# A change to a kernel

A Trainium2 kernel in raw Bass. Each change is traced through the code before it is run; then its result is given, and at the end why.

## The inputs

From the reference program:

~~~python
D_MODEL = 1024
BATCH = 1
SEQ = 256
DEPTH = 2
D_FF = 2816
CHUNK = 128
A_GROUPS = 8
A_GROUP_DIM = 128
A_WIDTH = A_GROUPS * A_GROUP_DIM
B_HEAD_DIM = 64
B_WIDTH = D_MODEL
B_HEADS = B_WIDTH // B_HEAD_DIM
DECAY_LORA = 64
AAA_LORA = 64
MV_LORA = 32
GATE_WIDTH = 2 * D_MODEL
SHIFT_WIDTH_FIRST = 3 * B_WIDTH + DECAY_LORA + AAA_LORA
SHIFT_WIDTH_REST = SHIFT_WIDTH_FIRST + MV_LORA
IN_WIDTH_FIRST = GATE_WIDTH + 2 * A_WIDTH + SHIFT_WIDTH_FIRST
IN_WIDTH_REST = GATE_WIDTH + 2 * A_WIDTH + SHIFT_WIDTH_REST
NORM_EPS = 1e-6
LN_EPS = 1e-5
GN_EPS = 64e-5
_first_inputs = first_inputs
_narrow_inputs = first_inputs
GRID_W = 64
CTX_LEN = 256
N_MIXERS = 3
HEAD_DIM = 64
ROPE_BASE = 10000.0
ROPE_PAIRS_PER_AXIS = HEAD_DIM // 4
Q_BLOCK = 128
NEG_INF = -1e30
DIFF_HEADS = D_MODEL // (2 * HEAD_DIM)
NA_HEADS = D_MODEL // HEAD_DIM
NA_KH_MAX = 8
NA_KW = 16
SWA_HEADS = D_MODEL // HEAD_DIM
SWA_KV_HEADS = SWA_HEADS // 4
SWA_WINDOW = 128
CONV_W = 3
def setup_inputs(seed=0):
    out = dict(first_inputs(seed))
    for name, value in second_inputs(seed + 1).items():
        if name != "x":
            out[name + "_2"] = value
    return out
def setup_inputs(seed=0):
    import zlib
    import numpy as np
    out = dict(_drawn_inputs(seed))
    spreads = {}
    factors = {'ada_b_2': 2.918,
     'norm_mix_2': 5.543,
     'ffn_conv_b_2': 7.887,
     'a_subln_2': 5.155,
     'b_rpb_2': 4.207}
    for name, (base, spread) in spreads.items():
        noise = np.random.default_rng([zlib.crc32(name.encode()), seed]).standard_normal(out[name].shape)
        drawn = base * np.exp(spread * noise) if base else spread * noise
        out[name] = __import__('jax').numpy.asarray(drawn.astype(out[name].dtype))
    for name, factor in factors.items():
        out[name] = (out[name] * factor).astype(out[name].dtype)
    return out
~~~

## The kernel

This version passes the check below. Parts that the changes do not touch are left out, as marked.

~~~python
from contextlib import ExitStack, contextmanager
import numpy as np
import concourse.bass as bass
from concourse import mybir
F32 = mybir.dt.float32
F32R = mybir.dt.float32r
ACT = mybir.ActivationFunctionType
ALU = mybir.AluOpType
AX = mybir.AxisListType
P = 128
D = 1024
T = 256
# ... lines 13 to 18 left out
CHUNK = 64
# ... lines 20 to 129 left out
    def next(self, view, k=1):
        if self.i is None:
            self.base[view] = self.base.get(view, 0) + k
            return self.base[view]
        self.local[view] = self.local.get(view, 0) + k
        return self.i * self.per[view] + (self.base.get(view, 0) + self.local[view])
# ... lines 136 to 144 left out
def build(nc, wstream, wada, vecs, cols, consts, x_in, ctx_in, mus, lora, lort, wst, convw, cc, lam,
          toe, rope, out, mod_scr, vfirst_scr):
    ctx = ExitStack()
    with ctx:
# ... lines 149 to 168 left out
        SS = sb("SS", [P, 32])
        RS = sb("RS", [P, 32])
        ST = sb("ST", [P, 64])
        RN = ST[:, 60:62]
        BN = sb("BN", [P, NT, HEADS])
        GAM = sb("GAM", [P, 32])
        MODC = sb("MODC", [P, 2, 4, KT, 2])
        MODS = sb("MODS", [P, 2, 2, KT, 2])
        CB = sb("CB", [P, KT, 32])
        GT = sb("GT", [P, 2, 2, 2, KT])
        arena = ring + (place["at"] - ring + 511) // 512 * 512
        KB = 1024
        def ar(name, kib, shape, dt=F32):
            return sb(name, shape, dt, at=arena + int(kib * KB))
        FT_hi, FT_lo = ar("FT_hi", 8, [P, FT, T], F32R), ar("FT_lo", 30, [P, FT, T], F32R)
        HID = ar("HID", 52, [P, 2, NT, 256])
        XN = ar("XN", 56, [P, NT, D])
        BC = ar("BC", 64, [P, 2, D])
        TF = ar("TF", 72, [P, 2, 512])
        HB_hi, HB_lo = ar("HB_hi", 78, [P, KT, T], F32R), ar("HB_lo", 86, [P, KT, T], F32R)
        R, K, V = ar("R", 0, [P, NT, D]), ar("K", 8, [P, NT, D]), ar("V", 16, [P, NT, D])
        KK, AA = ar("KK", 24, [P, NT, D]), ar("AA", 32, [P, NT, D])
        T1 = ar("T1", 40, [P, NT, D])
        LOR = ar("LOR", 48, [P, NT, 160])
        LORT = ar("LORT", 50, [P, 3, T])
        WA = ar("WA", 56, [P, 2, D])
        MU = ar("MU", 72, [P, SHIFT[1]])
        PREV = ar("PREV", 85, [P, 2, NT, 512])
        DIF = ar("DIF", 40, [P, NT, 512])
        ADAS = ar("ADAS", 89, [P, 2, 512])
        EX = ar("EX", 56, [P, 2, D])
        BP = ar("BP", 72, [P, NT, D])
        GTT = ar("GTT", 77, [CHUNK, P])
        CC_IN, CC = ar("CC_IN", 93, [P, 2 * KT]), ar("CC", 93.5, [P, 2 * KT])
        ABTS = ar("ABT0", 64, [P, 4, 4, P]), ar("ABT1", 80, [P, 4, 4, P])
        LG = ar("LG", 72, [P, 8, 256])
        XX, TM = ar("XX", 40, [P, 8, 2, CHUNK]), ar("TM", 44, [P, 8, CHUNK])
        PM, U = ar("PM", 46, [P, 2, 4, CHUNK]), ar("U", 48, [P, 2, 4, CHUNK])
        S, SG, ST_NEW = (ar(n, at, [P, 4, CHUNK]) for n, at in (("S", 50), ("SG", 52), ("ST_NEW", 53)))
        VA, UA = ar("VA", 8, [P, NT, D]), ar("UA", 16, [P, NT, D])
        MERG, GATE_A, GATE_B = (ar(n, at, [P, NT, D]) for n, at in (("MERG", 24), ("GATE_A", 32), ("GATE_B", 40)))
        WST = ar("WST", 48, [P, 8, P])
        SQ = ar("SQ", 56, [P, NT, D])
        XC = ar("XC", 0, [P, NT, D])
        QTX, QTC = ar("QTX", 8, [P, KT, T]), ar("QTC", 16, [P, KT, T])
        KTT = ar("KTT", 24, [P, KT, 2 * T])
        VV = ar("VV", 40, [P, 4, D])
        PR, PRB = ar("PR", 76, [P, 2, 2, 512]), ar("PRB", 72, [P, 2, 2, 512])
        AT = ar("AT", 84, [P, 2, 512])
        SC = ar("SC", 0, [P, 2, 2, 512])
        BIAS = ar("BIAS", 16, [P, 7, T])
        ROPE = ar("ROPE", 76, [P, 2, NT, 64])
        LAMB = ar("LAMB", 92, [P, 4, HD])
        QK = ar("QK", 64, [P, 512])
        SQH = ar("SQH", 72, [P, 2, 512])
        RB = ar("RB", 62, [P, 2, T])
        JUNK = ar("JUNK", 52, [P, D])
        DIAG = ar("DIAG", 60, [P, NT, P])
        RB_X, DIAG_X = ar("RB_X", 8, [P, T]), ar("DIAG_X", 9, [P, NT, P])
        US = ar("US", 52, [P, 2, NT, 512])
        CV = ar("CV", 76, [P, 2, 4, T])
        HV = ar("HV", 84, [P, 2, 2, T])
        CW = ar("CW", 88, [P, 4, 2 * FT])
        ACC = [ctx.enter_context(nc.psum_tensor(f"ACC{i}", [P, NT, 512], F32)) for i in range(2)]
        TPP = ctx.enter_context(nc.psum_tensor("TP", [P, 2, 512], F32))
        TP = [TPP[:, i, :] for i in range(2)]
        MM = ctx.enter_context(nc.psum_tensor("MM", [P, 2, 512], F32))
        M = [MM[:, i, :] for i in range(2)]
        A4 = [ACC[0][:, 0, :], ACC[0][:, 1, :], ACC[1][:, 0, :], ACC[1][:, 1, :]]
        MOD_BANK, SUM_BANK = (TP[0], A4[0], A4[1]), (A4[1], A4[0], A4[1])
        Y_ = A4[2:4]
        INV = (ACC[1], TPP)
        names = ["land0", "land1", "ada_land0", "ada_land1", "ada_land2", "ada_land3",
                 "ada_land4", "ada_land5", "ada_land6", "ada_land7", "ada_used", "ada_copied", "ada_sum", "gt_ready", "gt_copied", "bc0", "bc1", "kk_ready", "keys_ready", "kk_summed", "v_ready", "rk_land", "hi_ready", "lo_ready",
                 "unit_done", "acc_ready", "acc_free0", "acc_free1", "tp_ready", "tp_free0", "tp_free1",
                 "tf_ready", "hi_feat", "feat_ready", "xn_ready", "ss_ready", "rs_ready", "sil_ready",
                 "hid_ready", "bc_free", "phase_done", "p_ready", "mix_done", "shift0", "shift1", "zero_ready",
                 "mu_land", "mu_rest", "lora_tanh", "lora_tr", "sig_ready", "vsig_ready", "asig_ready",
                 "gn_done", "r_done", "bonus_ready", "merge_done", "res_ready", "x_half", "sq_ready", "sq_free", "diag_ready", "norm_ready",
# ... lines 248 to 254 stand in the diff
                 "o_ready", "o_copied", "o_free", "sc_free", "bias0", "bias1", "bias2", "bias_ready",
                 "bias_free", "u_copy", "x_rest", "table_land", "quarter_ready", "cv_ready", "cv_conv", "sg_ready", "hv_ready", "out_ready",
                 "out_land", "half_ready"]
        sem = {n: ctx.enter_context(nc.semaphore(n)) for n in names}
        block = ctx.enter_context(nc.Block())
        column_table = cols
        def row(v):
            return vecs[v:v + 1, :].broadcast_to([P, D])
        def whole(t):
            return t[:, :, :].rearrange("p t n -> p (t n)")
        def heads(t):
            return t[:, :, :].rearrange("p t (h d) -> p (t h) d", d=HD)
        def shifted(l, n):
            if n == 1:
                return LOR[:, :, 0:SHIFT[l] - 3 * D], SHIFT[l] - 3 * D, 3 * D
            n = max(n, 1)
            half = (n - 1) % 2
            return (R, K, V)[(n - 1) // 2][:, :, 512 * half:512 * half + 512], 512, 512 * (n - 1)
        def arrival(u):
            return raw[:, u % RAW, :], f"land{u % RAW}"
        CHUNKS = (slice(0, CHUNK), slice(CHUNK, 2 * CHUNK))
        def side(ch, n):
            return CHUNKS[ch ^ n % 2]
        def place(n, at=0):
            return slice(at + CHUNK * (n // 2), at + CHUNK * (n // 2) + CHUNK)
        def four(t):
            return t.rearrange("p (n x) -> p n x", x=CHUNK)
        def head(g, n):
            return slice(512 * g + HD * n, 512 * g + HD * n + HD)
        EACH = [[(s, q, hp) for q in range(NT) for hp in range(8)] for s in range(2)]
        ORDER = [0, 0, 1, 0, 1] * 5 + [0] + [1] * 6
        PAIR_TURNS = [EACH[s][ORDER[:n].count(s)] for n, s in enumerate(ORDER)]
        OWN_LAST = 25
        QUADS = [n for n, turn in enumerate(PAIR_TURNS) if turn[2] % 4 == 3]
        ROOT_AT, SCALE_AT, TURN_AT = OWN_LAST + 2, OWN_LAST + 3, OWN_LAST + 4
        def head_out(s, t, k, n=1):
            if s:
                return QTC[:, k:k + n, P * t:P * t + P]
            return XN[:, t, P * k:P * k + n * P].rearrange("p (h n) -> p h n", n=P)
        def turn_column(n):
            s, q, hp = PAIR_TURNS[n]
            return 16 * s + 8 * q + hp
        def bias_rows(n, r):
            q, hp = n // 8, n % 8
            dy = 3 - (2 * q + r)
            return (BIAS[64 * r:64 * r + 64, 2 * (n % 3):2 * (n % 3) + 2, :],
                    toe[hp, :, :, dy:dy + 4, :].rearrange("q h k c -> q h (k c)"))
        def ident(n=P):
            return K_[0:n, C_ID:C_ID + n]
        def diag_of(s, first):
            return DIAG_X if first and s == 0 else DIAG
        def rates_of(s, first):
            return RB_X[:, :] if first and s == 0 else RB[:, s, :]
        @block.sync
        def _(eng):
            x_rows = x_in.rearrange("a (t p) d -> p (a t) d", p=P)
            for u, name in enumerate(("x_land", "x_rest")):
                half = slice(512 * u, 512 * u + 512)
                eng.dma_start(X[:, :, half], x_rows[:, :, half]).then_inc(sem[name], 16)
                eng.dma_start(raw[:, u, :], wstream[u]).then_inc(sem[f"land{u}"], 16)
            def narrow(l):
                for u in low_rank_units(l):
                    eng.wait_ge(sem["lo_ready"], u + 1 - RAW)
                    eng.dma_start(raw[:, u % RAW, 0:unit_width(u)], wstream[u][:, 0:unit_width(u)]) \
                        .then_inc(sem[f"land{u % RAW}"], 16)
            def stream(a, b):
                for u in range(a, a + a % RAW):
                    eng.wait_ge(sem["lo_ready"], u + 1 - RAW)
                    eng.dma_start(raw[:, u % RAW, :], wstream[u]).then_inc(sem[f"land{u % RAW}"], 16)
                with eng.Fori((a + 1) // RAW, b // RAW) as i:
                    for s in range(RAW):
                        eng.wait_ge(sem["lo_ready"], i * RAW + (s + 1 - RAW))
                        eng.dma_start(raw[:, s, :], wstream[bass.ds(i * RAW + s, 1), :, :]
                                      .rearrange("a p n -> p (a n)")).then_inc(sem[f"land{s}"], 16)
                for u in range(b // RAW * RAW, b):
                    eng.wait_ge(sem["lo_ready"], u + 1 - RAW)
                    eng.dma_start(raw[:, u % RAW, :], wstream[u]).then_inc(sem[f"land{u % RAW}"], 16)
            landed = [0] * ADA_SLOTS
            def modulation(l):
# ... lines 334 to 373 left out
        def _(pe):
# ... lines 375 to 522 left out
            def turn(src, n, dst=None, k0=0):
                pe.wait_ge(sem[f"tp_free{st['tp'] % 2}"], c.next(f"tp_free{st['tp'] % 2}"))
                bank = TP[st["tp"] % 2]
# ... lines 526 to 580 left out
            def mixer(l):
# ... lines 582 to 589 left out
                bank = TP[st["tp"] % 2]
# ... lines 591 to 628 left out
                sums(1, C_TRIX)
                for t in range(NT):
                    for q in range(KT):
                        last = mm(M[0][:, 4 * q + 2 * t:4 * q + 2 * t + 2], T1[:, t, P * q:P * q + P],
                                  K_[:, C_CHUNK:C_CHUNK + 2], start=True, stop=True)
                last.then_inc(sem["gam_ready"], 1)
                mod_units(l, 6, 8)
                sums(1, C_TRI)
                for g in range(2):
                    for t in range(NT):
                        wkv_parallel(l, g, t)
                        wkv_chain(l, g, t)
                pe.drain().then_inc(sem["phase_done"], 1)
                c.next("phase_done", 4)
                if l:
                    pe.transpose(M[0][0:CHUNK, 0:P], GT[:, :, :, :, :].rearrange("p l w s k -> p (l w s k)"),
                                 ident()).then_inc(sem["gt_ready"], 1)
                gate_products(24)
                unit_wide(HA_hi, HA_lo, 1)
                st["b"] += 1
                pe.wait_ge(sem["y_done"], c.next("y_done", 2))
                for j in range(3):
                    block_wide(HA_hi, HA_lo)
                block_wide(HA_hi, HA_lo, between=lambda: half_features(R, "r_done", 0))
                block_wide(HA_hi, HA_lo, between=lambda: half_features(R, None, 1))
                block_wide(HA_hi, HA_lo)
                pe.wait_ge(sem["va_ready"], c.next("va_ready"))
                for t in range(NT):
                    pe.wait_ge(sem[f"acc_free{st['b'] % 2}"], c.next(f"acc_free{st['b'] % 2}"))
                    for g in range(8):
                        last = mm(ACC[st["b"] % 2][:, g // 4, P * (g % 4):P * (g % 4) + P], WST[:, g, :],
                                  VA[:, t, P * g:P * g + P], start=True, stop=True)
                    last.then_inc(sem["acc_ready"], 1)
                    st["b"] += 1
                block_wide(HA_hi, HA_lo)
                block_wide(HB_hi, HB_lo, fresh=True, between=lambda: half_features(VA, "xn_ready", 0))
                block_wide(HB_hi, HB_lo, between=lambda: half_features(VA, None, 1))
                block_wide(HA_hi, HA_lo, fresh=True)
                block_wide(HA_hi, HA_lo, between=lambda: half_features(MERG, "merge_done", 0))
                block_wide(HB_hi, HB_lo, fresh=True, mid=lambda: half_features(MERG, "merge_done", 1))
                block_wide(HB_hi, HB_lo, between=lambda: raw_half(0))
            def mod_units(l, a, b):
                for n in range(a, b):
                    group, k = divmod(n, 8)
                    bank = MOD_BANK[group]
                    pe.wait_ge(sem[f"ada_land{n % ADA_SLOTS}"], c.next(f"ada_land{n % ADA_SLOTS}", 16 * ada_parts(n)))
                    for j in range(4):
                        last = mm(bank[32 * j:32 * j + 32, :], CB[:, k, :],
                                  ADW[:, ada_slot(l, n), 512 * j:512 * j + 512], start=k == 0, stop=k == 7)
                    last.then_inc(sem["ada_used"], 1)
            def gate_products(n):
                a, b = st["gate"], min(st["gate"] + n, 24)
                if a == 0:
                    st["b"] += st["b"] % 2
                    pe.wait_ge(sem["acc_free0"], c.next("acc_free0"))
                    pe.wait_ge(sem["lo_ready"], c.next("lo_ready"))
                s = st["u"] % SPLIT
                for i in range(a, b):
                    k, t, m = i // 6, i // 3 % 2, i % 3
                    last = mm(ACC[0][:, t, :], (HA_hi, HA_hi, HA_lo)[m][:, k, P * t:P * t + P],
                              (w_hi, w_lo, w_hi)[m][:, s, 512 * k:512 * k + 512], start=k == 0 and m == 0, stop=False)
                if b == 24:
                    last.then_inc(sem["unit_done"], 1)
                    st["u"] += 1
                st["gate"] = b % 24
            def mod_sums(l, group):
                pe.wait_ge(sem["ada_copied"], 3 * l + group + 1)
                bank = SUM_BANK[group]
                for f in range(4):
                    at = 32 * group + 8 * f
                    last = mm(bank[:, at:at + 8], ADAS[:, group % 2, P * f:P * f + P],
                              K_[:, C_SEL:C_SEL + 8], start=True, stop=True)
                last.then_inc(sem["ada_sum"], 1)
            def turned_keys(i, p):
                g, t = divmod(i, 2)
                for n, src in enumerate((KK, R, AA, K)):
                    last = pe.transpose(TP[1 - p % 2][:, P * n:P * n + P],
                                        src[:, t, P * (4 * g + p):P * (4 * g + p) + P], ident())
                last.then_inc(sem["turned_ready"], 1)
# ... lines 708 to 721 stand in the diff
                for pair in range(2):
                    if pair:
                        pe.wait_ge(sem["abt_ready"], c.next("abt_ready", 2))
                        pe.wait_ge(sem["lg_ready"], c.next("lg_ready"))
                    for p in (2 * pair, 2 * pair + 1):
                        for b in range(2):
                            at = 256 * (p % 2) + P * b
                            for tok in CHUNKS:
                                for hb, of in enumerate(CHUNKS):
                                    last = mm(M[hb][tok, at:at + P].rearrange("p (a n) -> p a n", a=2),
                                              ABT[of, p, 2 + b, tok], ABT[of, p, 0:2, tok], start=True, stop=True)
                    last.then_inc(sem["gram_ready"], 1)
                    if pair == 0:
                        if i == 0:
                            pe.wait_ge(sem["exp_ready"], c.next("exp_ready", 6))
                        unit = 8 + 4 * i
                        mod_units(l, unit, unit + in_grams)
                        if i == 0:
                            mod_sums(l, 0)
                if (g, t) == (1, 0):
                    mod_sums(l, 1)
                if (g, t) == (1, 1):
                    mod_sums(l, 2)
                for h in range(2):
                    if h:
                        mod_units(l, unit + in_grams, unit + in_grams + behind_turn)
                    pe.wait_ge(sem["xt_ready"], c.next("xt_ready"))
                    if i and h == 0:
                        pe.wait_ge(sem["y_done"], c.next("y_done", 2))
                    for n in range(4):
                        for ch, tok in enumerate(CHUNKS):
                            xt, one = XX[tok, 4 * h + n, 1, :], K_[tok, C_ID64:C_ID64 + CHUNK]
                            mm(INV[h][tok, 0, CHUNK * n:CHUNK * n + CHUNK], xt, one, start=True, stop=True)
                            last = mm(INV[h][CHUNKS[1 - ch], 1, CHUNK * n:CHUNK * n + CHUNK], one, xt,
                                      start=True, stop=True)
                    last.then_inc(sem["u_ready"], 1)
                pe.wait_ge(sem["lg_ready"], c.next("lg_ready"))
                if (g, t) == (1, 0) or l and (g, t) == (0, 1):
                    pe.wait_ge(sem["v_ready"], c.next("v_ready"))
                for n in range(8):
                    for ch, tok in enumerate(CHUNKS):
                        mm(M[n % 2][side(ch, n), place(n)], LG[tok, n, P:P + CHUNK], V[tok, t, head(g, n)],
                           start=n < 2, stop=False)
                for j in range(1, 6):
                    for h in range(2):
                        if i == 3 and j > 1 and h == 0:
                            gate_products(1)
                        pe.wait_ge(sem["x_ready"], c.next("x_ready"))
                        for n in range(4):
                            for ch, tok in enumerate(CHUNKS):
                                last = mm(INV[h][CHUNKS[1 - ch], 0, CHUNK * n:CHUNK * n + CHUNK],
                                          LG[tok, 4 * h + n, 0:CHUNK], XX[tok, 4 * h + n, 0, :], start=True, stop=True)
                        last.then_inc(sem["t_ready"], 1)
                    if i == 3 and j > 1:
                        gate_products(1)
                    if j == 5:
                        pe.wait_ge(sem["tm_ready"], c.next("tm_ready"))
                        for n in range(8):
                            for ch, tok in enumerate(CHUNKS):
                                mm(Y_[n % 2][side(ch, n), place(n)], LG[tok, n, P + CHUNK:P + 2 * CHUNK],
                                   V[tok, t, head(g, n)], start=n < 2, stop=False)
                        pe.wait_ge(sem["tm_ready"], c.next("tm_ready"))
                        for n in range(8):
                            for ch in range(2):
                                across = CHUNKS[1 - ch]
                                last = mm(TP[n % 2][side(ch, n), place(n)], TM[across, n, :], XX[across, n, 1, :],
                                          start=True, stop=True)
                            if n >= 6:
                                last.then_inc(sem["u_ready"], 1)
                        break
                    for h in range(2):
                        pe.wait_ge(sem["tm_ready"], c.next("tm_ready"))
                        for n in range(4):
                            for ch, tok in enumerate(CHUNKS):
                                across = CHUNKS[1 - ch]
                                xt, tm = XX[across, 4 * h + n, 1, :], TM[across, 4 * h + n, :]
                                mm(INV[h][tok, 0, CHUNK * n:CHUNK * n + CHUNK], xt, tm, start=True, stop=True)
                                last = mm(INV[h][across, 1, CHUNK * n:CHUNK * n + CHUNK], tm, xt,
                                          start=True, stop=True)
                        last.then_inc(sem["u_ready"], 1)
                pe.wait_ge(sem["x_ready"], c.next("x_ready", 2))
            def wkv_chain(l, g, t):
# ... lines 804 to 809 stand in the diff
                        if i < 2:
                            mod_units(l, 11 + 4 * i, 12 + 4 * i)
                        if i == 3:
                            gate_products(3)
                        pe.wait_ge(sem["s_done"], c.next("s_done"))
                    for n in range(8):
                        of = CHUNKS[n % 2]
                        last = mm(M[n % 2][side(ch, n), place(n)], ABT[of, n // 2, 0, rows], S[of, n // 2, :],
                                  start=False, stop=True)
                    last.then_inc(sem["pp_ready"], 1)
                    for n in range(8):
                        of = CHUNKS[n % 2]
                        mm(Y_[n % 2][side(ch, n), place(n)], ABT[of, n // 2, 1, rows], S[of, n // 2, :],
                           start=False, stop=False)
                    if ch and i < 3:
                        pe.wait_ge(sem["abt_ready"], c.next("abt_ready", 0) + 1)
                    for n in range(8):
                        p, of = n // 2, CHUNKS[n % 2]
                        mm(TP[ch][of, CHUNK * p:CHUNK * p + CHUNK], K[rows, t, head(g, n)], V[rows, t, head(g, n)],
                           start=p == 0, stop=False)
                    pe.wait_ge(sem["pm_even"], c.next("pm_even"))
                    pe.wait_ge(sem["pm_odd"], c.next("pm_odd"))
                    for n in range(8):
                        half = side(ch, n)
                        last = mm(M[n % 2][rows, place(n, 256)], XX[half, n, 1, :], PM[half, n % 2, n // 2, :],
                                  start=False, stop=True)
                    last.then_inc(sem["uu_ready"], 1)
                    if i < 3:
                        if (i, ch) == (0, 0):
                            pe.wait_ge(sem["keys_ready"], c.next("keys_ready"))
                        turned_keys(i + 1, ch)
                    if i == 3:
                        gate_products(3)
                    pe.wait_ge(sem["u_copied"], c.next("u_copied"))
                    for n in range(8):
                        p, of = n // 2, CHUNKS[n % 2]
                        last = mm(TP[ch][of, CHUNK * p:CHUNK * p + CHUNK], AA[rows, t, head(g, n)], U[rows, n % 2, p, :],
                                  start=False, stop=True)
                    last.then_inc(sem["s_ready"], 1)
                    for n in range(8):
                        last = mm(Y_[n % 2][side(ch, n), place(n)], LG[rows, n, CHUNK:P], U[rows, n % 2, n // 2, :],
                                  start=False, stop=True)
# ... lines 852 to 857 stand in the diff
                    block_wide(*((HB_hi, HB_lo) if s else (HA_hi, HA_lo)), fresh=j in (0, 6),
                               between=first_scores if j + 1 == len(turned) else None)
                    if l and j == 0:
                        normed_features(XC, 1)
                    for _, _, (g, _) in turned[j]:
                        half_features(XN, "q_ready", g // 2)
                    if l == 0 and j in (1, 2):
                        normed_half(X, 0, j - 1, first=True)
            def pair_free(pair):
                pe.wait_ge(sem[f"acc_free{pair}"], c.next(f"acc_free{pair}", 0) + 1)
            def first_scores():
                for b in range(2):
                    pe.wait_ge(sem[f"tp_free{b}"], c.next(f"tp_free{b}", 0) + 1)
                st["z"] = (st["b"] + 1) % 2
                pair_free(st["z"])
                scores(0, 0, 0, 0)
            def scores(n, s, q, hp):
                keys = slice(T, 2 * T) if s else slice(0, 2 * T)
                for hb in range(2):
                    rows = slice(HD * hb, HD * hb + HD)
                    pe.wait_ge(sem["sc_free"], c.next("sc_free"))
                    mm(ACC[(n + st["z"]) % 2][:, hb, 0:keys.stop - keys.start], (QTC if s else QTX)[rows, hp, P * q:P * q + P],
                       KTT[rows, hp, keys], start=True, stop=True).then_inc(sem["sc_ready"], 1)
            def turn_probs(n, s, heads_):
                nk = 2 if s else 4
                for hb in range(heads_):
                    pe.wait_ge(sem["mix_ready"], c.next("mix_ready"))
                    pe.wait_ge(sem[f"tp_free{st['tp'] % 2}"], c.next(f"tp_free{st['tp'] % 2}"))
                    for k in range(nk):
                        last = pe.transpose(TP[st["tp"] % 2][:, P * k:P * k + P],
                                            (PRB if heads_ == 2 else PR)[:, n % 2, hb, P * k:P * k + P], ident())
                    last.then_inc(sem["tp_ready"], 1)
                    st["tp"] += 1
            def values(n, s, hp, heads_):
                nk, w = 2 if s else 4, P // heads_
                pe.wait_ge(sem["o_free"], c.next("o_free"))
                for hb in range(heads_):
                    pe.wait_ge(sem["at_ready"], c.next("at_ready"))
                    for k in range(nk):
                        kt = k if s == 0 else 2 + k
                        last = mm(M[n % 2][:, w * hb:w * hb + w], AT[:, st["at"] % 2, P * k:P * k + P],
                                  VV[:, kt, P * hp + w * hb:P * hp + w * hb + w], start=k == 0, stop=k == nk - 1)
                    st["at"] += 1
                last.then_inc(sem["o_ready"], 1)
            def values_across(n, hp):
                pe.wait_ge(sem["o_free"], c.next("o_free"))
                pe.wait_ge(sem["at_ready"], c.next("at_ready", 2))
                for k in range(4):
                    for hb in range(2):
                        rows = slice(HD * hb, HD * hb + HD)
                        last = mm(M[n % 2][rows, 0:P], VV[:, k, P * hp + HD * hb:P * hp + HD * hb + HD],
                                  AT[:, (st["at"] + hb) % 2, P * k:P * k + P], start=k == 0, stop=k == 3)
                st["at"] += 2
                last.then_inc(sem["o_ready"], 1)
            def head_feature(s, g):
                pe.wait_ge(sem["xn_ready"], c.next("xn_ready"))
                pe.wait_ge(sem[f"tp_free{st['tp'] % 2}"], c.next(f"tp_free{st['tp'] % 2}"))
                for k in range(2):
                    for t in range(NT):
                        last = pe.transpose(TP[st["tp"] % 2][:, (NT * k + t) * P:(NT * k + t + 1) * P],
                                            head_out(s, t, 2 * g + k)[:, 0, :], ident())
                last.then_inc(sem["tp_ready"], 1)
                st["tp"] += 1
            def head_features(s):
                for g in range(KT // 2):
                    head_feature(s, g)
            def attend_pair():
                turn_probs(0, 0, 1)
                pair_free(1 - st["z"])
                scores(1, *PAIR_TURNS[1])
                scores(2, *PAIR_TURNS[2])
                for n in range(1, 33):
                    if n < 30:
                        scores(n + 2, *PAIR_TURNS[n + 2])
                    values(n - 1, PAIR_TURNS[n - 1][0], PAIR_TURNS[n - 1][2], 1)
                    if n < 32:
                        turn_probs(n, PAIR_TURNS[n][0], 1)
                    if n - TURN_AT in (0, 1):
                        for g in (2 * (n - TURN_AT), 2 * (n - TURN_AT) + 1):
# ... lines 937 to 991 left out
        class Side:
# ... lines 993 to 1009 left out
            def bank(self):
                self.tp += 1
                return TP[(self.tp - 1) % 2]
# ... lines 1013 to 1027 left out
        def _(act):
# ... lines 1029 to 1157 left out
            def turned(n, p):
                act.wait_ge(sem["turned_ready"], c.next("turned_ready"))
                act.activation(ABTS[n % 2][:, p, :, :].rearrange("p a n -> p (a n)"), TP[1 - p % 2][:, :], ACT.Copy) \
                    .then_inc(sem["abt_ready"], 1)
            def wkv(l, n, between=None):
# ... lines 1163 to 1175 left out
                for j in range(1, 6):
                    for h in range(2):
# ... lines 1178 to 1182 left out
                        else:
                            act.activation(XX[:, h:8:2, 1, :],
                                           TP[h][:, 0:256].rearrange("p (n x) -> p n x", n=4),
# ... lines 1186 to 1189 left out
                for ch, rows in enumerate(CHUNKS):
                    act.wait_ge(sem["pp_ready"], c.next("pp_ready"))
                    act.activation(PM[rows, 0, :, :], four(M[0][rows, 0:256]), ACT.Copy).then_inc(sem["pm_even"], 1)
                    act.wait_ge(sem["uu_ready"], c.next("uu_ready"))
                    act.activation(U[rows, :, :, :].rearrange("p a n x -> p a (n x)"), MM[rows, :, 256:512], ACT.Copy) \
                        .then_inc(sem["u_copied"], 1)
                    if n < 3:
                        turned(n + 1, ch)
# ... lines 1198 to 1485 left out
        def _(dve):
# ... lines 1487 to 1699 left out
                v = vector()
                tt(KK[:, :, :], K[:, :, :], both(v), ALU.mult).then_inc(sem["kk_ready"], 1)
                dve.drain().then_inc(sem["bc_free"], 1)
                dve.wait_ge(sem["ss_ready"], c.next("ss_ready"))
                dve.tensor_reduce(SS[:, :], heads(AA), AX.X, ALU.add)
                dve.drain().then_inc(sem["kk_summed"], 1)
                rates(32, floor=1e-24)
            def mask(col, n, width=P):
                return K_[:, col:col + width].unsqueeze(1).broadcast_to([P, n, width])
            def mod_columns(l, group):
                dve.wait_ge(sem["ada_sum"], 3 * l + group + 1)
                sums = SUM_BANK[group][:, 32 * group:32 * group + 32] \
                    .rearrange("p (f j s) -> p f j s", f=4, j=4)
                for m in (2 * group, 2 * group + 1):
                    at = G_ADA + 48 * l + 8 * m
                    bias = COL[:, at:at + 8].rearrange("p (a f) -> p f a", f=4).unsqueeze(3).broadcast_to([P, 4, 2, 2])
                    if m in (2, 5):
                        dst = GT[:, l, m // 3, :, :].rearrange("p s (a f) -> p f a s", f=4)
                    else:
                        dst = MODC[:, l, (0, 1, None, 2, 3)[m], :, :].rearrange("p (a f) s -> p f a s", f=4)
                    tt(dst, sums[:, :, 2 * (m % 2):2 * (m % 2) + 2, :], bias, ALU.add)
                dve.drain()
                if group != 1:
                    w = group // 2
                    gain = (G_NMIX, G_NFFN)[w] + 8 * l
                    stt(MODS[:, l, w, :, :], MODC[:, l, 2 * w + 1, :, :], 1.0, per_head(COL[:, gain:gain + 8], KT, 2),
                        ALU.add, ALU.mult)
            def wkv(l, g, t):
                if (g, t) == (0, 0):
                    scaled_keys(1)
                if l and (g, t) == (0, 1):
                    v_residual(slice(1, 2), 0)
                    dve.drain().then_inc(sem["v_ready"], 1)
                if t == 0:
                    dve.drain()
                    dve.memset(S[:, :, :], 0.0)
                    dve.drain().then_inc(sem["s_zero"], 1)
                if (g, t) == (0, 0):
                    scaled_rest(1)
                    dve.drain().then_inc(sem["keys_ready"], 1)
                for h in range(2):
                    dve.wait_ge(sem["gram_ready"], c.next("gram_ready"))
                    for hb in range(2):
                        last = tt(LG[:, 4 * h + hb:4 * h + 4:2, :], M[hb][:, :].rearrange("p (a n) -> p a n", a=2),
                                  mask(C_GRAM, 2, 256), ALU.mult)
                    last.then_inc(sem["lg_ready"], 1)
                    dve.drain()
                    low = LG[:, 4 * h:4 * h + 4, 0:CHUNK]
                    tt(low, low, mask(C_ID64, 4, CHUNK), ALU.add)
                    dve.drain()
                    tt(XX[:, 4 * h:4 * h + 4, 1, :], low, mask(C_PAIR_T, 4, CHUNK), ALU.mult).then_inc(sem["xt_ready"], 1)
                for group in {(0, 1): (0,), (1, 1): (1, 2)}.get((g, t), ()):
                    mod_columns(l, group)
                for j in range(5):
                    for h in range(2):
                        dve.wait_ge(sem["t_ready"], c.next("t_ready"))
                        tt(TM[:, 4 * h:4 * h + 4, :], INV[h][:, 0, 0:256].rearrange("p (n x) -> p n x", n=4),
                           mask(C_LEVEL + CHUNK * j, 4, CHUNK), ALU.mult).then_inc(sem["tm_ready"], 1)
                    if g and j in (2, 3):
                        split(1)
                    if (g, t) == (0, 0) and j < 3:
                        shift_mix(l, 6, (j,))
                        if l == 0 and j == 2:
                            dve.drain().then_inc(sem["v_ready"], 1)
                    if l and (g, t) == (0, 1) and j < 3:
                        v_residual(slice(0, 2), 1, (j,))
                        if j == 2:
                            dve.drain().then_inc(sem["v_ready"], 1)
                    if g == 0 and j >= 3:
                        bonus(l, g, t, j - 3)
                    if g and j in (0, 1, 4):
                        bonus(l, g, t, min(j, 2))
                if g == 0:
                    bonus(l, g, t, 2)
                for ch, rows in enumerate(CHUNKS):
                    at = 16 * g + 2 * t + ch
                    gam = GAM[:, at:at + 13:4].unsqueeze(2).broadcast_to([P, 4, CHUNK])
                    other = CHUNKS[1 - ch]
                    dve.wait_ge(sem["pp_ready"], c.next("pp_ready"))
# ... lines 1779 to 1785 stand in the diff
                    y = four(R[:, t, 512 * g:512 * g + 512])
                    dve.tensor_copy(y[rows, 0:8:2, :], four(Y_[0][rows, 0:256]))
                    dve.tensor_copy(y[rows, 1:8:2, :], four(Y_[1][other, 0:256])).then_inc(sem["y_done"], 1)
                    dve.drain()
            def pass_block():
                e.skip(2, 1)
                split(2)
            def group_norm():
                dve.tensor_reduce(SS[:, :], heads(R), AX.X, ALU.add)
                dve.drain()
                ts(RS[:, :], SS[:, :], -1.0 / HD, None, ALU.mult)
                dve.drain()
                tt(heads(R), heads(R), per_head(RS[:, :], 32, HD), ALU.add)
                dve.drain()
                tt(whole(T1), whole(R), whole(R), ALU.mult)
                dve.drain()
                dve.tensor_reduce(SS[:, :], heads(T1), AX.X, ALU.add)
                dve.drain()
                pass_block()
                rates(32, HD, GN_EPS)
                dve.wait_ge(sem["rs_ready"], c.next("rs_ready"))
                tt(heads(R), heads(R), per_head(RS[:, :], 32, HD), ALU.mult)
                v = vector()
                dve.drain()
                tt(R[:, :, :], R[:, :, :], both(v), ALU.mult)
                dve.drain().then_inc(sem["bc_free"], 1)
                pass_block()
                v = vector()
                tt(R[:, :, :], R[:, :, :], both(v), ALU.add)
                dve.drain().then_inc(sem["bc_free"], 1)
                dve.wait_ge(sem["bonus_ready"], c.next("bonus_ready"))
                tt(whole(R), whole(R), whole(SQ), ALU.add)
                dve.drain().then_inc(sem["gn_done"], 1)
                dve.drain().then_inc(sem["r_done"], 1)
            def mixer(l):
                if l == 0:
                    dve.wait_ge(sem["table_land"], c.next("table_land", 16))
                raw_features(G_MIX + 8 * l, ffn_residual, narrow=True)
                for n in range(7):
                    e.skip(2, 1)
                    if n < 5:
                        split(2)
                    if n == 0:
                        dve.wait_ge(sem["mu_land"], c.next("mu_land", 32))
                    if n == 2:
                        dve.wait_ge(sem["mu_rest"], c.next("mu_rest", 16))
                    if l == 0 and n == 2:
                        lam_factor()
                    if n == 5:
                        unit_keys()
                    if n < 6:
                        shift_mix(l, n)
                e.skip_turns(1)
                prepare(l)
                e.b += 4
                c.next("acc_ready", 4)
                for g in range(2):
                    for t in range(NT):
                        wkv(l, g, t)
                e.b += e.b % 2
                phase()
                group_norm()
                if l:
                    dve.wait_ge(sem["gt_ready"], c.next("gt_ready"))
                    dve.tensor_copy(GTT[:, :], M[0][0:CHUNK, 0:P]).then_inc(sem["gt_copied"], 1)
                dve.wait_ge(sem["wst_land"], c.next("wst_land", 16))
                tt(WST[:, :, :], WST[:, :, :], mask(C_TRIU, 8), ALU.mult)
                pass_block()
                pass_block()
                features_plain(HB_hi, HB_lo, (0,))
                dve.wait_ge(sem["gelu_ready"], c.next("gelu_ready", 2))
                dve.tensor_reduce(ST[:, 0:2], VA[:, :, :], AX.X, ALU.add)
                dve.drain()
                ts(ST[:, 2:4], ST[:, 0:2], -1.0 / D, None, ALU.mult)
                dve.drain()
                for t in range(NT):
                    ts(VA[:, t, :], VA[:, t, :], ST[:, 2 + t:3 + t], None, ALU.add)
                dve.drain().then_inc(sem["res_ready"], 1)
                pass_block()
                dve.wait_ge(sem["ss_ready"], c.next("ss_ready"))
# ... lines 1866 to 2442 left out
~~~

## The check

Each version is built for the chip and then run in the instruction-level simulator with its race detector on. The run must end, and the outputs must be finite and agree with the reference within bounds. A version can fail by a data race, a semaphore race, a deadlock, NaN or inf, wrong values, a read of memory that it has not written, or a refusal by the build. The simulator fills memory that was never written with NaN and refuses most reads of bytes that still belong to an earlier tile.

## Change 1, to the kernel above

~~~diff
--- before.py
+++ after.py
@@ -248,7 +248,7 @@
                  "rb_ready", "rs_pre", "cw_land", "rope_land", "exp_ready",
                  "exp_used", "param_land", "v_stored", "vf_land", "gam_ready", "turned_ready", "abt_ready",
                  "gram_ready", "lg_ready", "xt_ready", "t_ready", "tm_ready", "u_ready", "x_ready", "pp_ready",
-                 "pm_even", "pm_odd", "uu_ready", "u_copied", "s_ready", "y_ready", "s_done", "y_done",
+                 "pm_even", "pm_odd", "uu_ready", "u_copied", "s_ready", "y_ready", "s_done", "st_read", "y_done",
                  "s_zero", "wst_land", "va_ready", "gelu_ready", "gate_ready", "const_land", "x_land",
                  "ctx_land", "cc_land", "cc_ready", "mod_stored", "lam_ready", "lam_exp",
                  "lam_land", "q_ready", "sc_ready", "max_ready", "prob_ready", "mix_ready", "at_ready",
@@ -708,14 +708,14 @@
             def wkv_parallel(l, g, t):
                 i = 2 * g + t
                 ABT = ABTS[i % 2]
-                in_grams, behind_turn = ((2, 1), (2, 1), (3, 1), (4, 0))[i]
+                in_grams, behind_turn = ((1, 2), (1, 2), (2, 2), (2, 2))[i]
                 if i == 0:
                     pe.wait_ge(sem["keys_ready"], c.next("keys_ready"))
                     pe.wait_ge(sem["ada_copied"], 3 * l + 1)
                     turned_keys(i, 0)
                     turned_keys(i, 1)
                 else:
-                    pe.wait_ge(sem["s_done"], c.next("s_done"))
+                    pe.wait_ge(sem["st_read"], c.next("st_read", 2))
                 for p in (2, 3):
                     pe.wait_ge(sem["abt_ready"], c.next("abt_ready"))
                     turned_keys(i, p)
@@ -804,6 +804,8 @@
                 i = 2 * g + t
                 ABT = ABTS[i % 2]
                 for ch, rows in enumerate(CHUNKS):
+                    if i and ch == 0:
+                        pe.wait_ge(sem["s_done"], c.next("s_done"))
                     if t == 0 and ch == 0:
                         pe.wait_ge(sem["s_zero"], c.next("s_zero"))
                     if ch:
@@ -852,6 +854,7 @@
                     last.then_inc(sem["y_ready"], 1)
                 if i == 3:
                     c.next("s_done")
+                    c.next("st_read", 2)
             def project(l):
                 turned = turned_after(l)
                 for j, (s, _, _) in enumerate(projections(l)):
@@ -1779,7 +1782,7 @@
                     dve.tensor_copy(PM[other, 1, :, :], four(M[1][other, 0:256])).then_inc(sem["pm_odd"], 1)
                     tt(SG[:, :, :], S[:, :, :], gam, ALU.mult)
                     dve.wait_ge(sem["s_ready"], c.next("s_ready"))
-                    tt(ST_NEW[:, :, :], four(TP[ch][:, 0:256]), gam, ALU.mult)
+                    tt(ST_NEW[:, :, :], four(TP[ch][:, 0:256]), gam, ALU.mult).then_inc(sem["st_read"], 1)
                     dve.drain()
                     tt(S[:, :, :], ST_NEW[:, :, :], SG[:, :, :], ALU.add).then_inc(sem["s_done"], 1)
                     dve.wait_ge(sem["y_ready"], c.next("y_ready"))
~~~

### Trace

1. The hunks, in order.
 - `names` gains the semaphore `st_read`.
 - In `wkv_parallel`, the `(in_grams, behind_turn)` table changes from (2,1),(2,1),(3,1),(4,0) to (1,2),(1,2),(2,2),(2,2). It sets the position of `mod_units`, which write `MOD_BANK` and increment `ada_used`.
 - The head of `wkv_parallel` for i > 0 waits on `st_read` (2 per block) instead of `s_done`.
 - `wkv_chain` gains an `s_done` wait at ch 0 for i > 0.
 - The end of the chain at i = 3 counts `st_read` by 2.
 - The Vector product that reads `TP[ch]` into `ST_NEW` now increments `st_read`.

2. Counts of `st_read`. Vector makes two increments per block, eight per layer. The PE waits for 2, 4, 6 at i = 1, 2, 3, and `c.next("st_read", 2)` after i = 3 brings the base to 8. In layer 1 the first wait is for 10. Producer and consumer agree.

3. Counts of `s_done`. Block 0: the ch 1 wait takes 1. Block 1: ch 0 takes 2, ch 1 takes 3. Block 3 ends with ch 0 at 6, ch 1 at 7, and the closing `c.next("s_done")` gives 8. Vector supplies 8. These counts close.

4. Does the weaker head wait expose a TP bank? `turned_keys(i, 2)` writes `TP[1]` and `turned_keys(i, 3)` writes `TP[0]`. The Vector reads are `four(TP[ch][:, 0:256])`, and the increment is attached to that reading instruction, so it fires on completion. The second increment covers `TP[1]`, the first `TP[0]`. ScalarE's reads of both banks are covered by the two `abt_ready` waits in `for p in (2, 3)`. This closes.

5. Does `S` lose its order? The parallel part reads no `S`. The first reader is `ABT[of, n // 2, 0, rows], S[of, n // 2, :]` in the chain, after the new `s_done` wait. At i = 2 Vector clears `S`, and `pe.wait_ge(sem["s_zero"], ...)` still stands before the read. This closes.

6. Do the early grams overwrite live data in M? The previous chain waited for `pm_even`, `pm_odd` and `u_copied` at ch 1, which end all reads of `M[0]` and `M[1]`. The Y banks are rewritten only after the `y_done` wait at h = 0. This closes.

7. Modulation units by hand. Block i starts at `unit = 8 + 4 * i`; group is `n // 8`.
 - i = 0: unit 8 in the grams, 9 and 10 behind the turn, 11 in the chain.
 - i = 1: 12; then 13 and 14; 15 in the chain.
 - i = 2: 16, 17; then 18, 19.
 - i = 3: 20, 21; then 22, 23.
 Each unit still occurs once and in order, so the landing counts and `start=k == 0, stop=k == 7` keep their sequence.

8. Does each `mod_sums` still follow its group's last unit? Group 0 (units 0 to 7) ends with `mod_units(l, 6, 8)`, before block 0. Group 1 (8 to 15) ends in chain 1, before `mod_sums(l, 1)` at (1, 0). Both hold.

9. Group 2 covers units 16 to 23. At (g, t) = (1, 1) the PE order is: `mod_units(l, 20, 22)` inside pair 0, the pair 1 grams, then `if (g, t) == (1, 1): mod_sums(l, 2)`, and only afterwards, at `if h:`, `mod_units(l, 22, 24)`. With the old (4, 0) all of 20 to 23 preceded the sums; now 22 and 23 follow them.

10. What does `mod_sums(l, 2)` need? It waits `pe.wait_ge(sem["ada_copied"], 3 * l + group + 1)`, hence 3 in layer 0, and then reads `ADAS[:, 0, ...]`, the copy of group 2's accumulated bank `A4[1]`. That bank is complete only at unit 23 (k = 7). The increments available before the wait leave `ada_used` at 22. The copying code and its wait are left out. A copy of the finished sum has to wait for the eighth unit, 24 in layer 0, and the increments for 23 and 24 sit behind the PE's own wait. Thus PE waits for the copy, the copy waits for PE, and `mod_columns` for groups 1 and 2 waits at `ada_sum` for 3.

11. Could another queue issue the missing units? `mod_units` is PE code, and the PE stream cannot pass its semaphore wait; the Trainium skill's PSUM page says matmuls start and complete in program order. The cycle stands on every schedule. Were the hidden copy not to wait for unit 23, the group would be copied short of two products, giving a race or wrong values instead; the passing order, with all eight units before the sums, fits the full wait.

12. Weighing: the `st_read` split is sound by steps 2 to 6. The fault is the table entry (2, 2) at i = 3, met in layer 0's last block before any output. The forecast is that the PE stalls for ever at `ada_copied` >= 3, and the run ends as a deadlock.

Verdict before the run: it deadlocks (chance of passing: 3 in 100).

### Result

The version deadlocked.

~~~text
DeadlockException: Deadlock detected!
simulate(): machine quiescent with 30 timeline(s) still parked — deadlock:
  core 0 I-14259: parked on SemWait { wait: SyncWait { sync_type: semaphore, id: 110, ant_name: Some("ada_used"), wait_mode: sem_ge_imm, wait_value: Some(24), wait_reg: None }, receive_overhead_ns: 8 }
  core 0 I-17416: parked on SemWait { wait: SyncWait { sync_type: semaphore, id: 112, ant_name: Some("ada_sum"), wait_mode: sem_ge_imm, wait_value: Some(3), wait_reg: None }, receive_overhead_ns: 7 }
  core 0 I-20683: parked on SemWait { wait: SyncWait { sync_type: semaphore, id: 140, ant_name: Some("phase_done"), wait_mode: sem_ge_imm, wait_value: Some(4), wait_reg: None }, receive_overhead_ns: 8 }
[cut]
~~~

## Trying a fix

Steps 9 to 11 found this cycle. The printed `ada_used` >= 24 is the copier's wait, and `ada_sum` >= 3 is Vector's in `mod_columns`; the message is cut before any `ada_copied` wait. Only the table's entry for i = 3 needs `(4, 0)`, putting units 22 and 23 before `mod_sums`.

~~~diff
--- before.py
+++ after.py
@@ -709,5 +709,5 @@
                 i = 2 * g + t
                 ABT = ABTS[i % 2]
-                in_grams, behind_turn = ((1, 2), (1, 2), (2, 2), (2, 2))[i]
+                in_grams, behind_turn = ((1, 2), (1, 2), (2, 2), (4, 0))[i]
                 if i == 0:
                     pe.wait_ge(sem["keys_ready"], c.next("keys_ready"))
~~~

Units 20 to 23 now all precede `mod_sums(l, 2)`, so `ada_used` reaches 24 before the PE waits for the copy, and 48 in layer 1. The other three table entries and the `st_read` split stay. The new risk is a race that the deadlock hid, from the last block or layer 1; the printed counts of `st_read` and `s_done` close at 8 per layer, so this weighs little. Chance of passing: 90 in 100.

The patched version passed the check.

The run confirms that four units before the group 2 sums end the cycle; the patched version was not run on a chip. That the copier owns the `ada_used` wait is a guess at left-out lines. The patch cures the fault and gives up the new split at i = 3, so no unit follows the first turn there. Printed lines suggest another place: `mod_sums(l, 2)` after `mod_units` at `if h:`; this is untested, and it rests on the copier's left-out lines, whose order against the waits of that block is not printed.

## Why change 1 failed

The deciding rule comes from the code: an in-order queue must not wait on a result that needs its own later increments. Before the change, the pair `(4, 0)` for the last block issued all its units in the grams, ahead of the sums, and that order protected the wait in `mod_sums`. The cycle is in real semaphore waits, so a chip would hang as well (not run).

The trace in hindsight. The forecast was right, by the real cause. Steps 9 and 10 decided it. One detail of step 10 is false: "`mod_columns` for groups 1 and 2 waits at `ada_sum` for 3". In layer 0 group 1 waits for 2, already supplied by `mod_sums(l, 1)`; of the two, group 2 alone waits for 3. Step 10 inferred the copy's wait from left-out lines; the message's `ada_used` wait and the pass of the patched version agree with it, though the waiting line is not printed. That pass also shows no simulator fault in the `st_read` split of steps 2 to 6.

To carry over. When a table redistributes units of work around a handshake on the same in-order queue, count, for every entry, the units issued before each wait whose result depends on their total.
